# A change to a kernel

A Trainium2 kernel in Tile. Each change is traced through the code before it is run; then its result is given, and at the end why.

## The inputs

From the reference program:

~~~python
D_MODEL = 2048
BATCH = 1
SEQ = 256
DEPTH = 1
POOL_WIDTH = D_MODEL // 4
POOL_WINDOWS = (2, 4, 8, 16)
N_POOL_GROUPS = len(POOL_WINDOWS)
POOL_GROUP = POOL_WIDTH // N_POOL_GROUPS
RWKV_WIDTH = D_MODEL - POOL_WIDTH
HEAD_SIZE = 64
N_RWKV_HEADS = RWKV_WIDTH // HEAD_SIZE
DECAY_LORA = 64
AAA_LORA = 64
GATE_LORA = 224
RWKV_IN = 3 * RWKV_WIDTH + DECAY_LORA + AAA_LORA + GATE_LORA
IN_WIDTH = POOL_WIDTH + RWKV_IN
D_FF = 5632
MACARON_WEIGHT = 0.5
N_SUBLAYERS = 3
N_MOD = 3
NORM_EPS = 1e-6
LN_X_EPS = 1e-5 * HEAD_SIZE
kernel_name = 'hybrid_pool_rwkv7_macaron_block'
_drawn_inputs = setup_inputs
def setup_inputs(seed: int = 0) -> dict:
    key = jax.random.key(seed)
    ks = jax.random.split(key, 32)
    f32 = jnp.float32
    L, D = DEPTH, D_MODEL
    def nrm(k, shape, scale):
        return jax.random.normal(k, shape, f32) * scale
    return {
        'x': nrm(ks[0], (BATCH, SEQ, D), 1.0),
        'c': nrm(ks[1], (BATCH, D), 1.0),
        'w_ada': nrm(ks[2], (L, D, N_SUBLAYERS * N_MOD * D), 0.1 * D ** -0.5),
        'b_ada': nrm(ks[3], (L, N_SUBLAYERS * N_MOD * D), 0.02),
        'norm_pre': 1.0 + nrm(ks[4], (L, N_SUBLAYERS, D), 0.05),
        'norm_post': 1.0 + nrm(ks[5], (L, N_SUBLAYERS, D), 0.05),
        'ffn1_w_gate': nrm(ks[6], (L, D, D_FF), D ** -0.5),
        'ffn1_w_up': nrm(ks[7], (L, D, D_FF), D ** -0.5),
        'ffn1_w_down': nrm(ks[8], (L, D_FF, D), D_FF ** -0.5),
        'w_in': nrm(ks[9], (L, D, IN_WIDTH), D ** -0.5),
        'mu_shift': jax.random.uniform(ks[10], (L, RWKV_IN), f32, 0.0, 1.0),
        'pool_w': nrm(ks[11], (L, N_POOL_GROUPS, POOL_GROUP, POOL_GROUP), POOL_GROUP ** -0.5),
        'pool_scale': 1.0 + nrm(ks[12], (L, POOL_WIDTH), 0.1),
        'w0': jax.random.uniform(ks[13], (L, RWKV_WIDTH), f32, -6.0, 1.0),
        'w2': nrm(ks[14], (L, DECAY_LORA, RWKV_WIDTH), 0.1 * DECAY_LORA ** -0.5),
        'a0': nrm(ks[15], (L, RWKV_WIDTH), 0.1),
        'a2': nrm(ks[16], (L, AAA_LORA, RWKV_WIDTH), 0.5 * AAA_LORA ** -0.5),
        'g2': nrm(ks[17], (L, GATE_LORA, RWKV_WIDTH), GATE_LORA ** -0.5),
        'k_k': 0.85 + nrm(ks[18], (L, RWKV_WIDTH), 0.05),
        'k_a': 1.0 + nrm(ks[19], (L, RWKV_WIDTH), 0.05),
        'r_k': nrm(ks[20], (L, N_RWKV_HEADS, HEAD_SIZE), 0.1),
        'lnx_w': 1.0 + nrm(ks[21], (L, RWKV_WIDTH), 0.05),
        'lnx_b': nrm(ks[22], (L, RWKV_WIDTH), 0.02),
        'w_out': nrm(ks[23], (L, D, D), D ** -0.5),
        'ffn2_w_gate': nrm(ks[24], (L, D, D_FF), D ** -0.5),
        'ffn2_w_up': nrm(ks[25], (L, D, D_FF), D ** -0.5),
        'ffn2_w_down': nrm(ks[26], (L, D_FF, D), D_FF ** -0.5),
    }
def setup_inputs(seed=0):
    import zlib
    import numpy as np
    out = dict(_drawn_inputs(seed))
    spreads = {}
    factors = {'w2': 8.0, 'k_k': 2.977, 'lnx_b': 5.743}
    for name, (base, spread) in spreads.items():
        noise = np.random.default_rng([zlib.crc32(name.encode()), seed]).standard_normal(out[name].shape)
        drawn = base * np.exp(spread * noise) if base else spread * noise
        out[name] = jnp.asarray(drawn.astype(out[name].dtype))
    for name, factor in factors.items():
        out[name] = (out[name] * factor).astype(out[name].dtype)
    return out
~~~

## The kernel

This version passes the check below. Parts that the changes do not touch are left out, as marked.

~~~python
from contextlib import ExitStack, nullcontext
import numpy as np
import concourse.bacc as bacc
import concourse.bass as bass
import concourse.tile as tile
from concourse import mybir
from concourse.bass_utils import run_bass_kernel_spmd
F32 = mybir.dt.float32
F32R = mybir.dt.float32r
AF = mybir.ActivationFunctionType
ALU = mybir.AluOpType
PSUM = bass.MemoryType.PSUM
P = 128
T = 256
D = 2048
KD = D // P
# ... lines 17 to 21 left out
MERGE = 4
# ... lines 23 to 30 left out
R = 1536
NP = R // P
RWKV_IN = 3 * R + 64 + 64 + 224
C = 64
NC = T // C
# ... lines 36 to 41 left out
def constant_pack():
    p, f = np.arange(P)[:, None], np.arange(P)[None, :]
    q, j = p % C, np.arange(C)[None, :]
    same = (p // C == f // C).astype(np.float32)
# ... lines 46 to 50 left out
    parts = {
# ... lines 52 to 65 left out
class Block:
    def __init__(self, ctx, tc, I, out):
        self.ctx, self.tc, self.nc, self.I, self.out = ctx, tc, tc.nc, I, out
# ... lines 69 to 81 left out
    def tile(self, pool, shape, dt=F32, tag=None, **kw):
        return pool.tile(shape, dt, tag=tag, name=self.name(tag), **kw)
    def constants(self):
        nc, const = self.nc, self.const
        width = sum(w for _, w in CONST_LAYOUT)
        ct = self.tile(const, [P, width], tag="consts")
        nc.sync.dma_start(ct[:, :P + 32], self.I["consts"][:, :P + 32])
        self.consts = ct
        at = 0
# ... lines 91 to 93 left out
        self.ones = self.tile(const, [P, P], tag="ones")
# ... lines 95 to 99 left out
    def load_columns(self, groups, psum):
# ... lines 101 to 115 left out
        for items, used in sets:
            st = self.work()[:, 0, :P]
# ... lines 118 to 120 left out
            ps = self.tile(psum, [P, 512], tag="mm")[:, :P]
# ... lines 122 to 137 left out
        for off, take, ct, at in self.col[key]:
# ... lines 139 to 142 left out
        for off, take, ct, at in self.col[key]:
# ... lines 144 to 146 left out
    def load(self, w, kt0, nkt, c0, nc_, tag="raw", bufs=None):
        raw = self.tile(self.raws, [P, nkt, nc_], tag=tag, **({"bufs": bufs} if bufs else {}))
        self.nc.sync.dma_start(
            raw, w[kt0 * P:(kt0 + nkt) * P, c0:c0 + nc_].rearrange("(k p) c -> p k c", p=P))
        return raw
    def split(self, raw, into=None):
        nc = self.nc
        shape = list(raw.shape)
        hi, lo = into(shape) if into else [self.tile(self.split_pool, shape, F32R, tag=t) for t in ("hi", "lo")]
        with self.tc.high_priority() if self.gates else self.tc.high_priority(self.split_ahead):
            a = nc.scalar.copy(hi, raw)
            d = nc.vector.tensor_tensor(lo, raw, hi.bitcast(F32), ALU.subtract)
        if self.gates:
            for op, gate in zip((a, d), self.gates.pop(0)):
                self.after(op, gate, "urgency")
        return hi, lo
    def mm3(self, ps, hi, lo, x, start, stop):
        nc = self.nc
# ... lines 165 to 170 stand in the diff
            if len(vs) == 1:
                tasks += [[(vs[0], c0, 512) for c0 in (h * 1024, h * 1024 + 512)] for h in range(2)]
            else:
                for q, (k0, n) in enumerate(FIRST_BLOCKS):
                    tasks.append([(v, k0 * P, n * P) for v in vs])
                    self.ada_end[vs, q] = 4 * len(tasks)
            self.ada_end[vs] = 4 * len(tasks)
        self.ada_tasks = [(cols, k0) for cols in tasks for k0 in range(0, KD, 4)]
        self.ada_pos = 0
        self.mod = self.tile(self.const, [P, 9, KD], tag="mod")
    def ada_step(self, psum):
        nc = self.nc
        if self.ada_pos == len(self.ada_tasks):
            return
        cols, k0 = self.ada_tasks[self.ada_pos]
# ... lines 186 to 192 stand in the diff
        for kk in range(k0, k0 + 4, per):
            raw = self.tile(self.raws, [P, per, 2, width], tag="ada", bufs=self.ada_bufs)
            w = self.I["w_ada"][kk * P:(kk + per) * P, :].rearrange("(k p) c -> p k c", p=P)
            if (v0, c0 + width) == (v1, c1):
                nc.sync.dma_start(raw.rearrange("p k j c -> p k (j c)"), w[:, :, v0 * D + c0:v0 * D + c0 + 2 * width])
            else:
                for j, (v, c, _) in enumerate(cols):
                    nc.sync.dma_start(raw[:, :, j, :], w[:, :, v * D + c:v * D + c + width])
            for i in range(per):
                ck = self.csilu[:, kk + i:kk + i + 1]
                if kk + i == 0:
# ... lines 204 to 209 stand in the diff
            if v0 != v1:
                for i in range(2 * n):
                    nc.tensor.matmul(ps[:, i:i + 1], acc[:, i // n, i % n * P:(i % n + 1) * P], self.ones[:, :1],
                                     start=True, stop=True)
            else:
                flip = self.tile(self.raws, [P, 2 * width], tag="ada", bufs=self.ada_bufs)
                nc.vector.transpose(flip, acc.rearrange("p j c -> p (j c)"))
                sums = self.tile(self.small, [P, 2 * n, 4], tag="sums")
                nc.vector.tensor_reduce(sums.rearrange("p k q -> p (k q)"), flip.rearrange("p (b t) -> p b t", t=32),
                                        mybir.AxisListType.X, ALU.add)
                for q in range(4):
                    nc.tensor.matmul(ps[32 * q:32 * q + 32, :], self.quads, sums[:, :, q], start=True, stop=True)
            for j, (v, c, _) in enumerate(cols):
                for a, m, ap in self.columns("b_ada", v * KD + c // P, n):
                    nc.vector.tensor_tensor(self.mod[:, v, c // P + a:c // P + a + m], ps[:, j * n + a:j * n + a + m],
                                            ap, ALU.add)
    def ada_finish(self, upto, psum):
        while self.ada_pos < self.ada_end[upto]:
            self.ada_step(psum)
# ... lines 229 to 252 left out
        self.ln_exp(out, out, AF.Exp, scale=-0.5)
# ... lines 254 to 257 left out
        return self.tile(self.small, [P, 1], tag="row", bufs=32)
# ... lines 259 to 274 left out
    def pre_rows(self, tt, k0, n):
        cs = slice(k0 * P, (k0 + n) * P)
        return self.nc.scalar.activation(self.y[:, tt, cs], self.x[:, tt, cs], AF.Copy, scale=self.rpre[tt])
    def pre_block(self, s, k0, n, psum, gates=False):
# ... lines 279 to 285 left out
            ps = self.tile(psum, [P, 512], tag="mm").rearrange("p (k t) -> p k t", k=2)
# ... lines 287 to 312 left out
    def post_begin(self, s, weight, more, psum, rows, junk):
        nc = self.nc
        g = self.tile(self.small, [P, KD], tag="gpost")
        for a, n, ap in self.columns("norm_post", s * KD, KD):
            nc.vector.scalar_tensor_tensor(g[:, a:a + n], self.mod[:, 3 * s + 2, a:a + n], 1.0, ap,
                                           ALU.add, ALU.mult)
        if weight != 1.0:
            nc.vector.tensor_scalar(g, g, weight, None, ALU.mult)
        ps = self.tile(psum, [P, 512], tag="mm")
        nc.tensor.transpose(ps[:KD, :P], g, self.ident)
        flat = self.tile(self.small, [KD, P], tag="grow", bufs=1)
        nc.vector.tensor_copy(flat, ps[:KD, :P])
        dram = self.tile(self.dram, [D], tag="g")
        nc.scalar.dma_start(dram.rearrange("(k p) -> k p", p=P), flat)
        for h, row in enumerate(rows):
            nc.scalar.dma_start(row, dram[h * 1024:(h + 1) * 1024].partition_broadcast(P))
        self.post_g, self.junk, self.more = rows, junk, more
        self.stats = self.tile(self.small, [P, 2, 3, 5], tag="stats")
        self.base, self.chain = {}, ([], [])
    def post_rows(self, cb, tt, c0, n, y, total=None):
        nc = self.nc
        cs = slice(cb * 512 + c0, cb * 512 + c0 + n)
# ... lines 335 to 338 left out
        st = lambda i: self.stats[:, tt, i, piece:piece + 1]
# ... lines 340 to 422 left out
    def post_zz(self, tt):
        self.rzz[tt] = self.row()
        return self.nc.vector.tensor_scalar(self.rzz[tt], self.stats[:, tt, 2, 4:5], self.base[tt][:, 2:3], self.rpost[tt],
                                            ALU.add, ALU.mult)
    def post_new(self, tt):
        self.up[tt] = self.row()
        return self.nc.vector.tensor_scalar(self.up[tt], self.rzz[tt], self.xz[tt], self.rpost[tt], ALU.add, ALU.mult)
    def pre_rsqrt(self, tt):
        parts = self.rsqrt_row(self.up[tt], *self.xbias[tt], 1.0 / D)
        self.rpre[tt] = parts[0]
        return parts
    def post_update(self, tt, k0, n):
        cs = slice(k0 * P, (k0 + n) * P)
        x = self.x[:, tt, cs]
        return self.nc.vector.scalar_tensor_tensor(x, self.y[:, tt, cs], self.rpost[tt], x, ALU.mult, ALU.add)
    def rows_mm(self, ps, tt, hi, lo, x, start, stop):
        nc = self.nc
        ts = slice(tt * P, (tt + 1) * P)
# ... lines 441 to 459 stand in the diff
                    held.append(piece)
                    continue
                for b in range(len(parts)):
                    use(b, *piece)
# ... lines 464 to 469 stand in the diff
        nc = self.nc
        for q, (b0, bn) in enumerate(blocks):
            block(b0, bn)
            for i, (w, c0, n, outs, parts) in enumerate(loads):
                k0, kn = b0, bn
                if parts is not None and b0 + bn <= MERGE:
                    if b0 + bn < MERGE:
                        tick(q, i)
                        continue
                    k0, kn = 0, MERGE
                raw = self.load(w, k0, kn, c0, n)
                tick(q, i)
                nk = min(kn, (512 if self.gates else piece) // n)
                row, t0, t1 = outs, 0, KD - 1
                if parts is not None:
                    banks = [outs() for _ in parts]
                    row = [((2 * b + j) * P, bank[:, j, :], j == 0, j == 1) for b, bank in enumerate(banks)
                           for j in range(2)]
                    t0, t1 = k0, k0 + kn - 1
                for pc in range(0, kn, nk):
                    hi, lo = self.split(raw[:, pc:pc + nk, :])
                    for off, ps, first, last in row:
                        for k in range(nk):
                            kt = k0 + pc + k
                            cs = slice(off, off + P)
                            self.mm3(ps, hi[:, k, cs], lo[:, k, cs], self.hT[:, kt],
                                     first and kt == t0, last and kt == t1)
                if parts is not None:
                    for part, bank in zip(parts, banks):
                        if k0 == 0:
# ... lines 500 to 506 stand in the diff
        acts = []
        bank = lambda: self.tile(mm, [P, 2, T], tag="mm")
        pair = lambda dt: self.tile(actp, [P, 2, 2, T], dt, tag="act")
        def tick(more=True):
            nonlocal chunk
            chunk += 1
            if more and int(chunk / every) > int((chunk - 1) / every):
                self.ada_step(mm)
        def act(gate, up, spare=False):
            nonlocal last
            s = self.tile(actp, [P, 2, T], tag="silu", bufs=2)
            last = nc.scalar.activation(s, gate, AF.Silu)
            nc.vector.tensor_tensor(s, s, up, ALU.mult)
            a = self.work_as(F32R) if spare else pair(F32R)
            nc.scalar.copy(a[:, :, 0, :], s)
            nc.vector.tensor_tensor(a[:, :, 1, :], s, a[:, :, 0, :].bitcast(F32), ALU.subtract)
            acts.extend([a[:, 0], a[:, 1]])
# ... lines 524 to 531 left out
        for i in range(0, len(spilled), 2):
            for which, w in enumerate((wg, wu)):
                parts = [a[:, :, which, :] for a in spilled[i:i + 2]]
# ... lines 535 to 541 left out
        for gi, n in enumerate(groups):
            for f in range(f0 if gi else FF_OUTER + spill, f0 + n, 2):
                pss = []
                for w in (wg, wu):
                    ps = bank()
                    pss.append(ps)
                    for kc in range(2):
                        raw = self.load(w, 8 * kc, 8, f * P, 2 * P)
                        tick()
                        for pc in range(2):
                            hi, lo = self.split(raw[:, 4 * pc:4 * pc + 4, :])
                            for c in range(2):
                                for k in range(4):
                                    kt = 8 * kc + 4 * pc + k
                                    cs = slice(c * P, (c + 1) * P)
# ... lines 557 to 560 left out
            if final:
# ... lines 562 to 564 left out
                total = self.tile(actp, [P, 1024], tag="act")
                post_begin(rows, [junk[:, i, :] for i in range(2)])
            for cb in range(4):
                apart = final and cb == 3
                banks = [self.tile(mm, [P, 512], tag="mm") for _ in range(3 if apart else 2)]
                def load(kc):
                    raw = self.load(wd, f0 + 4 * kc, 4, cb * 512, 512)
                    tick(not final)
                    return raw
                def done(tt, c0, n, ps):
                    y = self.y[:, tt, cb * 512 + c0:cb * 512 + c0 + n]
                    if gi == 0:
                        nc.vector.tensor_copy(y, ps)
                    elif final:
                        t = total[:, tt * 512 + c0:tt * 512 + c0 + n]
                        self.post_rows(cb, tt, c0, n, t, lambda: nc.vector.tensor_tensor(t, y, ps, ALU.add))
                    else:
# ... lines 582 to 588 stand in the diff
        self.nc.sync.dma_start(self.x[:, tt, :], self.I["x"][tt * P:(tt + 1) * P, :])
    def store(self, tt):
        for q in range(4):
            self.post_update(tt, 4 * q, 4)
            cs = slice(q * 512, (q + 1) * 512)
            self.nc.sync.dma_start(self.out[tt * P:(tt + 1) * P, cs], self.x[:, tt, cs])
    def shift(self, out, ps, key, i):
        nc = self.nc
        nc.scalar.activation(out, ps, AF.Copy, scale=self.column("1-" + key, i))
        nc.vector.scalar_tensor_tensor(out[:, 1:], ps[:, :T - 1], self.column(key, i), out[:, 1:],
                                       ALU.mult, ALU.add)
    def dense(self, w, c0, n, x, cb):
        ps = self.tile(self.mm, [P, 2, T], tag="mm")
        for kc in range(2):
            raw = self.load(w, 8 * kc, 8, c0, n * P)
            self.tick()
            for pc in range(4):
                hi, lo = self.split(raw[:, 2 * pc:2 * pc + 2, :])
                for c in range(n):
                    for k in range(2):
                        kt = 8 * kc + 2 * pc + k
                        cs = slice(c * P, (c + 1) * P)
# ... lines 611 to 618 left out
    def mixer(self, ctx):
        nc, tc, I = self.nc, self.tc, self.I
        pool = lambda name, bufs, **kw: ctx.enter_context(tc.tile_pool(name=name, bufs=bufs, **kw))
        self.chunks, self.every = 0, ADA_MIXER
        self.mm = pool("mmx", 2, space=PSUM)
        self.pa = pool("pa", 1, space=PSUM)
        self.w1 = pool("w1", 1)
        self.w2p = pool("w2p", 2)
        self.split_pool = pool("splitx", 4)
        self.gp = pool("gp", 3)
        self.work = lambda: self.tile(self.gp, [P, 4, T], tag="G")
        w_in = I["w_in"]
# ... lines 631 to 636 left out
        def lora(i, ps):
            if i == 0:
                self.shift(xa, ps, "mu_shift", 36)
                last.append(nc.scalar.activation(xw[:C, :], xa[:C, :], AF.Tanh))
            else:
                key, j = (("mu_shift", 37), ("mu_tail", 0))[i - 1]
                t = self.tile(self.small, [P, T], tag="t1", bufs=4)
                self.shift(t, ps, key, j)
                last.append(nc.scalar.activation(xg[:, i - 1, :], t, AF.Sigmoid))
# ... lines 646 to 658 stand in the diff
                                     (352 - P, banks[1][:, 0, :], True, True)], None)]
        for which in range(3):
            loads.append((w_in, POOL_WIDTH + which * R, 2 * P,
                          [(i * P, banks[2 + which][:, i, :], i == 0, i == 1) for i in range(2)], None))
        self.outer(BLOCKS, loads, lambda k0, n: self.next_block(1, k0, n, self.mm), lambda q, i: self.tick() if q >= 3 else None, 512)
        for i in range(3):
            lora(i, banks[i // 2][:, i % 2, :])
        self.use_ln_exp(last)
        self.xw, self.xa, self.xg = xw, xa, xg
        for i in range(2):
            for which in range(3):
                take(which, i, banks[2 + which][:, i, :])
        for g in range(NP // 2):
            lw = self.load_lora(g)
            if g:
                for which in range(3):
                    self.dense(w_in, POOL_WIDTH + which * R + g * 2 * P, 2, self.hT,
# ... lines 676 to 683 stand in the diff
            self.dense(w_in, h * 2 * P, 2, self.hT, lambda i, ps: self.pool_branch(2 * h + i, ps))
        for k in range(KD):
            y = self.yT[:, k, :]
            nc.scalar.copy(self.hT[:, k, 0, :], y)
            nc.vector.tensor_tensor(self.hT[:, k, 1, :], y, self.hT[:, k, 0, :].bitcast(F32), ALU.subtract)
        self.ada_finish((5,), self.mm)
        self.every = ADA_OUT
        rows = [self.tile(self.gp, [P, 1024], tag="G") for _ in range(2)]
# ... lines 692 to 710 stand in the diff
        pw = self.tile(self.w2p, [P, P], tag="pool_w", bufs=1)
        nc.sync.dma_start(pw, self.I["pool_w"][i])
        work = self.tile(self.gp, [P, 2, NC, P], tag="G").rearrange("p a c t -> p (a c t)")
        u, *s = [work[:, n * (PAD + T):(n + 1) * (PAD + T)] for n in range(3)]
        for t in [u] + s:
            nc.vector.memset(t[:, :PAD], 0.0)
        nc.scalar.copy(u[:, PAD:], ps)
        cur, step = u, 1
        while step < win:
            nxt = s[0] if cur is not s[0] else s[1]
            nc.vector.tensor_tensor(nxt[:, PAD:], cur[:, PAD:], cur[:, PAD - step:PAD + T - step], ALU.add)
            cur, step = nxt, 2 * step
        pooled = s[0] if cur is not s[0] else s[1]
        head, rest = slice(PAD, PAD + 16), slice(PAD + 16, PAD + T)
# ... lines 725 to 727 left out
        po = self.tile(self.pa, [P, 512], tag="sa")[:, :T]
        nc.tensor.matmul(po, pw, pooled[:, PAD:], start=True, stop=True)
        nc.scalar.activation(self.yT[:, i, :], po, AF.Copy, scale=self.column("pool_scale", i))
    def load_lora(self, g):
        nc, I = self.nc, self.I
        cs = slice(g * 2 * P, (g + 1) * 2 * P)
        w2 = self.tile(self.w2p, [C + 1, 2 * P], tag="lw2")
        a2 = self.tile(self.w2p, [P, 2 * P], tag="la2")
        g2 = self.tile(self.w2p, [P, 2, 2 * P], tag="lg2")
        nc.sync.dma_start(w2[:C, :], I["w2"][:, cs])
        nc.sync.dma_start(w2[C:C + 1, :], I["w0"][cs].rearrange("(n p) -> n p", n=1))
        nc.sync.dma_start(a2[C:, :], I["a2"][:, cs])
        nc.sync.dma_start(g2[:, 0, :], I["g2"][:P, cs])
# ... lines 741 to 747 stand in the diff
        hs = (slice(0, C), slice(C, P))
        t1 = lambda: self.tile(self.small, [P, T], tag="t1", bufs=4)
        sa = lambda: self.tile(self.pa, [P, 512], tag="sa")
        ga = lambda: self.tile(self.pa, [P, 512], tag="ga")
        ch = lambda t: t.rearrange("p (c t) -> p c t", c=NC)
        ps = sa()
        for tt in range(2):
            nc.tensor.matmul(ps[:, tt * P:(tt + 1) * P], self.xw[:, tt * P:(tt + 1) * P], w2[:, cs],
                             start=True, stop=True)
        nc.tensor.matmul(ps[:, T:], a2[C:, cs], self.xa[C:, :], start=True, stop=True)
        e = self.tile(self.w2p, [P, 2 * T], tag="sig", bufs=1)
        self.ln_exp(e[:, :T], ps[:, :T], AF.Exp, scale=-1.0)
        self.ln_exp(e[:, T:], ps[:, T:], AF.Exp, scale=-1.0, bias=self.column("-a0", j))
# ... lines 761 to 766 stand in the diff
        ps = sa()
        L, ns = ps[:, :T], ps[:, T:]
        for tt in range(2):
            nc.tensor.matmul(L[:, tt * P:(tt + 1) * P], sg[:, tt * P:(tt + 1) * P], self.tri, start=True, stop=True)
        nc.tensor.matmul(ns, self.blocks, sq, start=True, stop=True)
        W = self.tile(self.w2p, [P, NC, C + 1], tag="W")
        nc.vector.memset(W[:, :, 0:1], 1.0)
        self.ln_exp(W[:, :, 1:], ch(L), AF.Exp)
        Wi = self.tile(self.w2p, [P, T], tag="Wi", bufs=1)
        self.ln_exp(Wi, L, AF.Exp, scale=-1.0)
        n2, nrm = t1(), t1()
        nc.vector.tensor_scalar(n2, ns, 1e-24, None, ALU.max)
        self.rsqrt(nrm, None, n2, sq, None, None)
        kk = self.tile(self.w2p, [P, T], tag="kk", bufs=1)
        nc.vector.scalar_tensor_tensor(kk, k, k_k, nrm, ALU.mult, ALU.mult)
# ... lines 782 to 818 stand in the diff
        zb = lambda: self.tile(self.pa, [P, 512], tag="zb")
        ch = lambda t: t.rearrange("p (c t) -> p c t", c=NC)
        NB = C // B
        blk = lambda t: t.rearrange("p c (b t) -> p c b t", b=NB)
        bm = self.bmask.unsqueeze(1).unsqueeze(3).broadcast_to([P, NC, NB, B])
        ex = self.tile(self.w2p, [P, NC, NB, B], tag="pm")
        nc.vector.tensor_tensor(ex, blk(T1), bm, ALU.mult)
        comp = self.tile(self.w1, [P, NC, B], tag="comp")
        nc.vector.tensor_reduce(comp, ex.rearrange("p c b t -> p c t b"), mybir.AxisListType.X, ALU.add)
        dg = self.tile(self.w2p, [P, NC, B, B], tag="pm")
        nc.vector.tensor_tensor(dg, comp.unsqueeze(2).broadcast_to([P, NC, B, B]),
                                self.imask.unsqueeze(1).unsqueeze(3).broadcast_to([P, NC, B, B]), ALU.mult)
# ... lines 831 to 836 stand in the diff
            n = B - 1 - s_
            tmp = self.tile(self.w1, [P, NC, B], tag="xt")
# ... lines 839 to 844 stand in the diff
        for c, h in units:
            nc.tensor.matmul(ps[hs[h], c], ZX[hs[h], c, 1], self.eye[hs[h]], start=True, stop=True)
# ... lines 847 to 858 stand in the diff
                nc.tensor.matmul(ps[hs[h], c, 1], pm[hs[h], c], ZX[hs[h], c, 1], start=True, stop=True)
            ZX = self.tile(self.w2p, [P, NC, 2, C], tag="ZX")
            if n < 4:
                nc.scalar.copy(ZX, ps)
# ... lines 863 to 868 stand in the diff
        ps = pb()[:, :NC * H].rearrange("p (c t) -> p c t", c=NC)
        for c, h in units:
            nc.tensor.matmul(ps[dn[h], c], T1[up[h], c, H:], ZX[up[h], c, 0, :H], start=True, stop=True)
# ... lines 872 to 900 stand in the diff
        G, ar, X, SV, S0, bt, W = (st[n] for n in ("G", "ar", "X", "SV", "S0", "bt", "W"))
        hs = (slice(0, C), slice(C, P))
        sb = lambda n: self.tile(self.pa, [P, 512], tag="sb")[:, :n]
        t2 = lambda: self.tile(self.w2p, [P, T], tag="t2", bufs=3)
        yp = self.tile(self.pa, [P, 512], tag="y")[:, :T]
        for c in range(NC):
            ps = sb(C)
            for h in range(2):
                q = hs[1 - h] if c == 0 else slice(0, P)
# ... lines 910 to 935 stand in the diff
        nc.tensor.matmul(ps, self.blocks, sq, start=True, stop=True)
        var, inv = t2(), t2()
        self.rsqrt(inv, ps, var, sq, 1.0 / C, LN_EPS)
        nc.vector.scalar_tensor_tensor(inv, yp, self.column("lnx_w", j), inv, ALU.mult, ALU.mult)
        nc.vector.scalar_tensor_tensor(inv, inv, self.column("lnx_b", j), st["bv"], ALU.add, ALU.add)
        ps = sb(T)
# ... lines 942 to 947 stand in the diff
        self.y = self.tile(self.big, [P, 2, D], tag="y")
        self.yT = self.y.rearrange("p t (k c) -> p (t k) c", c=T)
        self.hT = self.tile(self.big, [P, KD, 2, T], F32R, tag="hT")
        self.col = {}
        vec = lambda *names: [(n, I[n]) for n in names]
        self.csilu = self.tile(self.const, [P, KD], tag="csilu")
        nc.scalar.activation(self.csilu[:, :1], self.eps, AF.Silu)
        self.load_columns(vec("c"), mm)
        for a, n, ap in self.columns("c", 0, KD):
# ... lines 957 to 967 left out
        for tt in range(2):
            self.pre_begin(tt)
    def begin_rest(self, mm):
        nc, I = self.nc, self.I
# ... lines 972 to 975 left out
    def phase(self, ctx, raws, split, ada_bufs, split_ahead=0):
# ... lines 977 to 979 left out
        self.raws = ctx.enter_context(tc.tile_pool(name=self.name("raws"), bufs=raws))
        if split:
            self.split_pool = ctx.enter_context(tc.tile_pool(name=self.name("split"), bufs=split))
    def ffn_pools(self, ctx):
        tc = self.tc
        self.phase(ctx, 4, 4, 4)
        work = ctx.enter_context(tc.tile_pool(name=self.name("work"), bufs=2))
        self.work = lambda: self.tile(work, [P, 4, T], tag="work")
        self.work_as = lambda dt: self.tile(work, [P, 2, 2, T], dt, tag="work")
        mm = ctx.enter_context(tc.tile_pool(name=self.name("mm"), bufs=8, space=PSUM))
        return mm, ctx.enter_context(tc.tile_pool(name=self.name("act"), bufs=8))
    def run(self):
        I = self.I
        self.constants()
        with ExitStack() as ph:
            mm, actp = self.ffn_pools(ph)
            self.begin(mm)
            def block(k0, n):
                q = [b[0] for b in FIRST_BLOCKS].index(k0)
                self.ada_finish(((1, 0), q), mm)
                for tt in range(2):
                    self.pre_rows(tt, k0, n)
                self.pre_block(0, k0, n, mm)
            def tick(q, i):
                if q == len(FIRST_BLOCKS) - 1:
                    if i == 0:
                        self.begin_rest(mm)
                elif i in TICKS:
# ... lines 1008 to 1014 stand in the diff
        with ExitStack() as ph:
            mm, actp = self.ffn_pools(ph)
            def block(k0, n):
                self.next_block(2, k0, n, mm)
# ... lines 1019 to 1025 stand in the diff
FLAT = {"c", "b_ada", "norm_pre", "norm_post", "mu_shift", "pool_scale", "w0", "a0", "k_k", "k_a", "r_k",
        "lnx_w", "lnx_b"}
def host_layout(inputs):
    arrays = {}
    for n in NAMES:
        a = np.asarray(inputs[n])[0]
        arrays[n] = np.ascontiguousarray(a.reshape(-1) if n in FLAT else a)
    arrays["consts"] = constant_pack()
    return arrays
def kernel(**inputs):
    arrays = host_layout(inputs)
    nc = bacc.Bacc("TRN2", target_bir_lowering=False, num_devices=1)
    I = {n: nc.dram_tensor(f"in_{n}_dram", a.shape, F32, kind="ExternalInput").ap() for n, a in arrays.items()}
    out = nc.dram_tensor("out_0_dram", (T, D), F32, kind="ExternalOutput").ap()
    with tile.TileContext(nc) as tc, ExitStack() as ctx:
        Block(ctx, tc, I, out).run()
    r = run_bass_kernel_spmd(nc, [{f"in_{n}_dram": a for n, a in arrays.items()}], core_ids=[0])
    return np.asarray(r.results[0]["out_0_dram"]).reshape(1, T, D)
~~~

## The check

Each version is built for the chip and then run in the instruction-level simulator with its race detector on. The run must end, and the outputs must be finite and agree with the reference within bounds. A version can fail by a data race, a semaphore race, a deadlock, NaN or inf, wrong values, a read of memory that it has not written, or a refusal by the build. The simulator fills memory that was never written with NaN and refuses most reads of bytes that still belong to an earlier tile. Tile gives a tile its slot at its first write; tiles of one tag take their slots in the order in which the code first writes them, while other ready work may be reordered; a deadlock over slots is found when the kernel is built.

## Change 1, to the kernel above

~~~diff
--- before.py
+++ after.py
@@ -165,6 +165,10 @@
         nc.tensor.matmul(ps, hi, x[:, 0, :], start=start, stop=False)
         nc.tensor.matmul(ps, hi, x[:, 1, :], start=False, stop=False)
         nc.tensor.matmul(ps, lo, x[:, 0, :], start=False, stop=stop)
+    def warm(self, psum, n):
+        ps = self.tile(psum, [P, 512], tag="mm")
+        for _ in range(n):
+            self.nc.tensor.matmul(ps, self.ones, self.consts[:, :512], start=True, stop=True)
     def ada_begin(self, order):
         tasks, self.ada_end = [], {}
         for vs in order:
@@ -186,7 +190,6 @@
         width = cols[0][2]
         (v0, c0, _), (v1, c1, _) = cols
         per = 512 // width
-        self.ada_pos += 1
         if k0 == 0:
             self.acc = self.tile(self.accs, [P, 2, width], tag="acc")
         acc = self.acc
@@ -204,6 +207,7 @@
                     self.later(nc.vector.tensor_scalar(acc, raw[:, i], ck, None, ALU.mult))
                 else:
                     self.later(nc.vector.scalar_tensor_tensor(acc, raw[:, i], ck, acc, ALU.mult, ALU.add))
+        self.ada_pos += 1
         if k0 == KD - 4:
             n = width // P
             ps = self.tile(psum, [P, 512], tag="mm")[:, :2 * n]
@@ -441,19 +445,26 @@
         nc.tensor.matmul(ps, x[:, 0, ts], hi, start=start, stop=False)
         nc.tensor.matmul(ps, x[:, 0, ts], lo, start=False, stop=False)
         nc.tensor.matmul(ps, x[:, 1, ts], hi, start=False, stop=stop)
-    def rows_block(self, load, nkt, per, x, banks, apart, done, more=()):
-        parts = ((0, 0, 512), (1, 0, 256), (1, 256, 256)) if apart else ((0, 0, 512), (1, 0, 512))
+    def rows_block(self, load, nkt, per, x, banks, apart, done, more=(), warm=None, wide=1):
+        parts = ((0, 0, 512), (1, 0, 256), (1, 256, 256)) if apart else [
+            (tt, 512 * h, 512) for h in range(wide) for tt in range(2)]
         held = []
         def use(b, k0, hi, lo):
             tt, c0, n = parts[b]
-            cs = slice(c0, c0 + n)
+            cs = slice(c0 % 512, c0 % 512 + n)
             for k in range(per):
                 kt = k0 + k
                 self.rows_mm(banks[b][:, :n], tt, hi[:, k, cs], lo[:, k, cs], x(kt), kt == 0, kt == nkt - 1)
-        for kc in range(nkt // 4):
+        for kc in range(nkt // 4 * wide):
             raw = load(kc)
-            for pc in range(0, 4, per):
-                k0 = 4 * kc + pc
+            for pc in range(0, 4 // wide, per):
+                k0 = 4 // wide * kc + pc
+                if wide > 1:
+                    for h in range(wide):
+                        hi, lo = self.split(raw[:, pc:pc + per, 512 * h:512 * h + 512])
+                        for b in (2 * h, 2 * h + 1):
+                            use(b, k0, hi, lo)
+                    continue
                 n = len(held) if apart and k0 >= nkt - (4 + len(more)) * per else None
                 piece = (k0, *self.split(raw[:, pc:pc + per, :], more[n] if n is not None and n < len(more) else None))
                 if n is not None:
@@ -464,6 +475,8 @@
         for b, part in enumerate(parts):
             for piece in held:
                 use(b, *piece)
+            if apart and b == len(parts) - 1 and warm:
+                self.warm(warm, 5)
             with self.tc.high_priority() if apart else nullcontext():
                 done(*part, banks[b][:, :part[2]])
     def outer(self, blocks, loads, block, tick, piece):
@@ -500,7 +513,7 @@
                             nc.scalar.copy(part, bank)
                         else:
                             nc.vector.tensor_tensor(part, part, bank, ALU.add)
-    def ffn(self, wg, wu, wd, every, mm, actp, blocks, block, outer_tick, spill, spare, groups, post_begin, post_done):
+    def ffn(self, wg, wu, wd, every, mm, actp, blocks, block, outer_tick, spill, spare, groups, post_begin, post_done, ahead):
         nc = self.nc
         chunk = 0
         last = None
@@ -582,7 +595,7 @@
                         nc.vector.tensor_tensor(y, y, ps, ALU.add)
                     if apart and c0 + n == 512:
                         post_done(tt)
-                self.rows_block(load, n, 2, lambda k: acts[k], banks, apart, done)
+                self.rows_block(load, n, 2, lambda k: acts[k], banks, apart, done, warm=mm if ahead else None)
             f0 += n
             acts = []
     def load_x(self, tt):
@@ -646,13 +659,17 @@
         state, rkv = {}, {}
         def take(which, j, ps):
             t = self.tile(self.w2p, [P, T], tag="rkv"[which], bufs=4)
-            self.shift(t, ps, "mu_shift", which * NP + j)
+            with self.tc.high_priority(1000):
+                self.shift(t, ps, "mu_shift", which * NP + j)
             rkv[j, which] = t
-        def stage(n):
+        def stage(n, extra=None):
+            runs = [extra] if extra else []
+            if n - 1 in state:
+                runs.insert(0, self.rwkv_m(n - 1, state[n - 1]))
             if n - 2 in state:
-                self.rwkv_b(n - 2, state[n - 2])
-            if n - 1 in state:
-                self.rwkv_m(n - 1, state[n - 1])
+                runs.insert(0, self.rwkv_b(n - 2, state[n - 2]))
+            while runs:
+                runs = [run for run in runs if next(run, self) is not self]
         bank = lambda tag: self.tile(self.pa, [P, 2, T], tag=tag)
         banks = [bank(t) for t in ("sa", "ga", "pb", "zb", "sb")]
         loads = [(w_in, lora0, 352, [(0, banks[0][:, 0, :], True, False), (P, banks[0][:, 1, :], False, True),
@@ -676,8 +693,9 @@
                                lambda i, ps: take(which, 2 * g + i, ps))
             for i in range(2):
                 j = 2 * g + i
-                stage(j)
-                state[j] = self.rwkv_a(j, *(rkv[j, w] for w in range(3)), lw, i)
+                new = {}
+                stage(j, self.rwkv_a(new, j, *(rkv[j, w] for w in range(3)), lw, i))
+                state[j] = new
         stage(NP)
         stage(NP + 1)
         for h in range(2):
@@ -692,19 +710,20 @@
         junk = self.tile(self.gp, [P, 2, 512], tag="G")
         self.post_begin(1, 1.0, True, self.mm, rows, [junk[:, i, :] for i in range(2)])
         row = lambda t: self.tile(self.mm if t == "mm" else self.pa, [P, 512], tag=t)
-        for q, tags in enumerate((("mm", "mm"), ("sa", "ga"), ("pb", "zb"), ("sb", "y", "mm"))):
+        for q, tags in ((0, ("mm", "mm", "sa", "ga")), (2, ("pb", "zb")), (3, ("sb", "y", "mm"))):
             banks = [row(t) for t in tags]
             if q == 3:
                 self.ada_finish((6,), self.mm)
+            w = 2 if q == 0 else 1
             def load(kc):
-                raw = self.load(I["w_out"], 4 * kc, 4, q * 512, 512)
+                raw = self.load(I["w_out"], 4 // w * kc, 4 // w, q * 512, w * 512)
                 self.tick()
                 return raw
             def done(tt, c0, n, ps):
-                self.post_rows(q, tt, c0, n, ps)
+                self.post_rows(q + c0 // 512, tt, c0 % 512, n, ps)
             place = lambda tags: lambda shape: [self.tile(self.w2p, shape, F32R, tag=t) for t in tags]
             more = [place(t) for t in (("SV", "S0"), ("ZX", "bk")) * 2]
-            self.rows_block(load, KD, 1, lambda k: self.hT[:, k], banks, q == 3, done, more)
+            self.rows_block(load, KD, 1, lambda k: self.hT[:, k], banks, q == 3, done, more, self.mm, w)
     def pool_branch(self, i, ps):
         nc, win = self.nc, POOL_WINDOWS[i]
         PAD = 16
@@ -741,7 +760,7 @@
         self.later(nc.vector.memset(g2[:32, 1, :], 0.0))
         nc.sync.dma_start(g2[32:, 1, :], I["g2"][P:, cs])
         return w2, a2, g2
-    def rwkv_a(self, j, r, k, v, lw, i):
+    def rwkv_a(self, st, j, r, k, v, lw, i):
         nc = self.nc
         w2, a2, g2 = lw
         cs = slice(i * P, (i + 1) * P)
@@ -761,6 +780,7 @@
         self.ln_exp(e, e, AF.Ln, bias=1.0)
         self.ln_exp(e, e, AF.Exp, scale=-1.0)
         sg, a = e[:, :T], e[:, T:]
+        yield
         k_k = self.column("k_k", j)
         sq = t1()
         nc.scalar.activation(sq, k, AF.Square, scale=k_k)
@@ -782,37 +802,40 @@
         kp = t1()
         nc.scalar.activation(kp, a, AF.Identity, bias=self.column("1-k_a", j), scale=self.column("k_a", j))
         nc.vector.tensor_tensor(kp, kp, k, ALU.mult)
+        yield
         ar = self.tile(self.w2p, [P, NC, 2, C], tag="ar", bufs=3)
         nc.vector.tensor_tensor(ar[:, :, 0, :], ch(kk), W[:, :, :C], ALU.mult)
         nc.vector.tensor_tensor(ar[:, :, 1, :], ch(r), W[:, :, 1:], ALU.mult)
         nc.vector.tensor_tensor(kk, kk, a, ALU.mult)
-        bk = self.tile(self.w2p, [P, NC, 2, C], tag="bk")
-        for h in range(2):
-            nc.vector.scalar_tensor_tensor(bk[hs[h], :, h, :], ch(kk)[hs[h]], -1.0, ch(Wi)[hs[h]],
-                                           ALU.mult, ALU.mult)
-            nc.vector.tensor_tensor(bk[hs[h], :, 1 - h, :], ch(kp)[hs[h]], ch(Wi)[hs[h]], ALU.mult)
+        bk = self.tile(self.w2p, [P, NC, 3, C], tag="bk")
+        nc.vector.tensor_tensor(bk[:, :, 0, :], ch(kp), ch(Wi), ALU.mult)
+        nc.scalar.copy(bk[:, :, 2, :], bk[:, :, 0, :])
+        nc.vector.scalar_tensor_tensor(bk[:, :, 1, :], ch(kk), -1.0, ch(Wi), ALU.mult, ALU.mult)
+        pairs = [[bk[hs[h], c, 1 - h:3 - h, :].rearrange("p a t -> p (a t)") for c in range(NC)] for h in range(2)]
         G = self.tile(self.gp, [P, 2, NC, P], tag="G")
         T1 = self.tile(self.w2p, [P, NC, C], tag="T1")
         gm = self.gmask.unsqueeze(1).broadcast_to([P, NC, P])
         eye = self.eye.unsqueeze(1).broadcast_to([P, NC, C])
-        for h in range(2):
+        for h in (1, 0):
             ps = ga().rearrange("p (c t) -> p c t", c=NC)
             for c in range(NC):
-                nc.tensor.matmul(ps[:, c, :], bk[hs[h], c].rearrange("p a t -> p (a t)"),
+                nc.tensor.matmul(ps[:, c, :], pairs[h][c],
                                  ar[hs[h], c].rearrange("p a t -> p (a t)"), start=True, stop=True)
             nc.vector.tensor_tensor(G[:, h], ps, gm, ALU.mult)
             nc.vector.tensor_tensor(T1[hs[h]], G[hs[h], h, :, :C], eye[hs[h]], ALU.add)
             nc.scalar.copy(G[hs[h], h, :, :C], ar[hs[h], :, 0, :])
+        yield
         rk = t1()
         nc.vector.scalar_tensor_tensor(rk, r, self.column("r_k", j), kp, ALU.mult, ALU.mult)
         ps = sa()[:, :T]
         nc.tensor.matmul(ps, self.blocks, rk, start=True, stop=True)
         bv = self.tile(self.w2p, [P, T], tag="bv", bufs=3)
         nc.vector.tensor_tensor(bv, ps, v, ALU.mult)
-        return dict(G=G, ar=ar, W=W, bv=bv, g2=g2, cs=cs, T1=T1, bk=bk, v=v)
+        st.update(G=G, ar=ar, W=W, bv=bv, g2=g2, cs=cs, T1=T1, pairs=pairs, v=v)
+        yield
     def rwkv_m(self, j, st):
         nc = self.nc
-        T1, bk, v, W = (st[n] for n in ("T1", "bk", "v", "W"))
+        T1, pairs, v, W = (st[n] for n in ("T1", "pairs", "v", "W"))
         hs = (slice(0, C), slice(C, P))
         units = [(c, h) for c in range(NC) for h in range(2)]
         pb = lambda: self.tile(self.pa, [P, 512], tag="pb")
@@ -831,6 +854,11 @@
         ps = pb()[:, :NC * B * B]
         nc.tensor.matmul(ps, self.same, dg.rearrange("p c s t -> p (c s t)"), start=True, stop=True)
         ps = ps.rearrange("p (c s t) -> p c s t", c=NC, s=B)
+        bt = self.tile(self.w2p, [P, NC, P], tag="bt")
+        tp = zb().rearrange("p (c t) -> p c t", c=NC)
+        for c, h in units:
+            nc.tensor.transpose(tp[:, c, hs[h]], pairs[h][c], self.ident[hs[h], hs[h]])
+        nc.scalar.copy(bt, tp)
         x = self.tile(self.w1, [P, NC, B], tag="x")
         nc.vector.tensor_copy(x, self.imask.unsqueeze(1).broadcast_to([P, NC, B]))
         for s_ in range(B - 1):
@@ -839,6 +867,18 @@
             nc.vector.tensor_tensor(tmp[:, :, :n], ps[:, :, s_, s_ + 1:],
                                     x[:, :, s_:s_ + 1].broadcast_to([P, NC, n]), ALU.mult)
             nc.vector.tensor_tensor(x[:, :, s_ + 1:], x[:, :, s_ + 1:], tmp[:, :, :n], ALU.add)
+        yield
+        SV = self.tile(self.w2p, [P, NC, 2, C], tag="SV")
+        S0 = self.tile(self.w2p, [P, NC, 2, C], tag="S0")
+        ps = ch(zb()[:, :T])
+        for c, h in units:
+            nc.tensor.matmul(ps[hs[1 - h], c], v[hs[h], c * C:(c + 1) * C], self.center[hs[h]], start=True, stop=True)
+        for h in range(2):
+            nc.scalar.copy(SV[hs[1 - h], :, h, :], ps[hs[1 - h]])
+            nc.scalar.copy(S0[hs[1 - h], :, h, :], ps[hs[1 - h]])
+        wc = self.tile(self.w2p, [P, NC, 1], tag="wc")
+        nc.vector.tensor_copy(wc, W[:, :, C:])
+        yield
         ZX = self.tile(self.w2p, [P, NC, 2, C], tag="ZX")
         nc.vector.tensor_tensor(blk(ZX[:, :, 1, :]), x.unsqueeze(2).broadcast_to([P, NC, NB, B]), bm, ALU.mult)
         ps = ch(pb()[:, :T])
@@ -847,12 +887,14 @@
         nc.scalar.copy(ZX[:, :, 0, :], ps)
         X = self.tile(self.w2p, [P, NC, C], tag="X")
         for n in range(LEVEL0, 5):
+            yield
             ps = ch(pb()[:, :T])
             for c, h in units:
                 nc.tensor.matmul(ps[hs[h], c], T1[hs[h], c], ZX[hs[h], c, 0], start=True, stop=True)
             pm = self.tile(self.w2p, [P, NC, C], tag="pm")
             nc.vector.tensor_tensor(pm, ps, self.lmask[:, n * C:(n + 1) * C].unsqueeze(1).broadcast_to([P, NC, C]),
                                     ALU.mult)
+            yield
             ps = zb().rearrange("p (c z t) -> p c z t", c=NC, z=2)
             for c, h in units:
                 nc.tensor.matmul(ps[hs[h], c, 0], ZX[hs[h], c, 1], pm[hs[h], c], start=True, stop=True)
@@ -863,6 +905,7 @@
             else:
                 nc.scalar.copy(ZX[:, :, 0, :], ps[:, :, 0, :])
                 nc.scalar.copy(X, ps[:, :, 1, :])
+        yield
         up = [slice(h * C, h * C + C // 2) for h in range(2)]
         dn = [slice(h * C + C // 2, (h + 1) * C) for h in range(2)]
         H = C // 2
@@ -872,29 +915,13 @@
         pm = self.tile(self.w2p, [P, NC, C], tag="pm")
         nc.scalar.copy(pm[dn[0], :, :H], ps[dn[0]])
         nc.vector.tensor_copy(pm[dn[1], :, :H], ps[dn[1]])
+        yield
         ps = zb()[:, :NC * H].rearrange("p (c t) -> p c t", c=NC)
-        for c, h in units:
+        for c, h in [(c, 1 - h) for c, h in units]:
             nc.tensor.matmul(ps[up[h], c], pm[dn[h], c, :H], X[dn[h], c, H:], start=True, stop=True)
         nc.scalar.copy(X[up[0], :, H:], ps[up[0]])
         nc.vector.tensor_copy(X[up[1], :, H:], ps[up[1]])
-        SV = self.tile(self.w2p, [P, NC, 2, C], tag="SV")
-        S0 = self.tile(self.w2p, [P, NC, 2, C], tag="S0")
-        ps = ch(pb()[:, :T])
-        for c, h in units:
-            nc.tensor.matmul(ps[hs[1 - h], c], v[hs[h], c * C:(c + 1) * C], self.center[hs[h]], start=True, stop=True)
-        for h in range(2):
-            nc.scalar.copy(SV[hs[1 - h], :, h, :], ps[hs[1 - h]])
-            nc.scalar.copy(S0[hs[1 - h], :, h, :], ps[hs[1 - h]])
-        wc = self.tile(self.w2p, [P, NC, 1], tag="wc")
-        nc.vector.tensor_copy(wc, W[:, :, C:])
-        bkw = self.tile(self.w2p, [P, NC, 2 * C], tag="bkw", bufs=1)
-        nc.vector.tensor_tensor(bkw, bk.rearrange("p c a t -> p c (a t)"),
-                                W[:, :, C:].broadcast_to([P, NC, 2 * C]), ALU.mult)
-        bt = self.tile(self.w2p, [P, NC, P], tag="bt")
-        ps = zb().rearrange("p (c t) -> p c t", c=NC)
-        for c in range(NC):
-            nc.tensor.transpose(ps[:, c, :], bkw[:, c, :], self.ident)
-        nc.vector.tensor_copy(bt, ps)
+        yield
         st.update(X=X, SV=SV, S0=S0, bt=bt, W=wc)
     def rwkv_b(self, j, st):
         nc = self.nc
@@ -910,26 +937,33 @@
                 nc.tensor.matmul(ps[hs[h]], G[q, h, c, :C], S0[q, c, h, :], start=True, stop=True)
             rh = self.tile(self.w2p, [P, C], tag="rh")
             nc.scalar.copy(rh, ps)
+            yield
             ps = sb(C)
             for h in range(2):
                 nc.tensor.matmul(ps[hs[h]], X[hs[h], c], rh[hs[h]], start=True, stop=True)
             nc.scalar.copy(SV[hs[0], c, 0, :], ps[hs[0]])
             nc.vector.tensor_copy(SV[hs[1], c, 1, :], ps[hs[1]])
+            yield
             if c < NC - 1:
+                if c:
+                    sw = self.tile(self.w2p, [P, C], tag="sw", bufs=1)
+                    for h in range(2):
+                        nc.scalar.activation(sw[hs[h], :], S0[hs[h], c, h, :], AF.Copy, scale=W[hs[h], c, :])
                 ps = sb(C)
-                for h in range(2):
+                for h in (1, 0):
                     nc.tensor.matmul(ps[hs[h]], bt[:, c, hs[h]], SV[:, c, h, :], start=True, stop=True)
                 for h in range(2):
                     if c == 0:
-                        nc.scalar.copy(S0[hs[h], 1, h, :], ps[hs[h]])
+                        nc.scalar.activation(S0[hs[h], 1, h, :], ps[hs[h]], AF.Copy, scale=W[hs[h], c, :])
                     else:
-                        nc.vector.scalar_tensor_tensor(S0[hs[h], c + 1, h, :], S0[hs[h], c, h, :],
-                                                       W[hs[h], c, :], ps[hs[h]], ALU.mult, ALU.add)
+                        nc.vector.scalar_tensor_tensor(S0[hs[h], c + 1, h, :], ps[hs[h]], W[hs[h], c, :],
+                                                       sw[hs[h], :], ALU.mult, ALU.add)
             ts = slice(c * C, (c + 1) * C)
-            for h in range(2):
+            for h in (1, 0):
                 nc.tensor.matmul(yp[hs[h], ts], SV[:, c, h, :], G[:, h, c, C:], start=True, stop=c == 0)
                 if c > 0:
                     nc.tensor.matmul(yp[hs[h], ts], S0[hs[h], c, h, :], ar[hs[h], c, 1, :], start=False, stop=True)
+            yield
         sq = t2()
         nc.scalar.activation(sq, yp, AF.Square)
         ps = sb(T)
@@ -942,6 +976,7 @@
         for kt in range(2):
             nc.tensor.matmul(ps, st["g2"][:, kt, st["cs"]], self.xg[:, kt, :], start=kt == 0, stop=kt == 1)
         nc.vector.tensor_tensor(self.yT[:, 4 + j, :], inv, ps, ALU.mult)
+        yield
     def begin(self, mm):
         nc, I = self.nc, self.I
         self.x = self.tile(self.big, [P, 2, D], tag="x")
@@ -1008,7 +1043,7 @@
                     self.ada_step(mm)
             self.ffn(I["ffn1_w_gate"], I["ffn1_w_up"], I["ffn1_w_down"], ADA_FFN1, mm, actp, FIRST_BLOCKS, block, tick,
                      FF_SPILL, (FF_SPILL + FF_OUTER) // 2 - 8, GROUPS1,
-                     lambda *a: (self.ada_finish((3,), mm), self.post_begin(0, 0.5, True, mm, *a)), lambda tt: None)
+                     lambda *a: (self.ada_finish((3,), mm), self.post_begin(0, 0.5, True, mm, *a)), lambda tt: None, True)
         with ExitStack() as ph:
             self.phase(ph, 2, 0, 2, 300)
             self.mixer(ph)
@@ -1019,7 +1054,7 @@
             self.ffn(I["ffn2_w_gate"], I["ffn2_w_up"], I["ffn2_w_down"], ADA_FFN2, mm, actp, BLOCKS,
                      block, lambda q, i: None, 0, 0, GROUPS2,
                      lambda *a: (self.ada_finish((8,), mm), self.post_begin(2, 0.5, False, mm, *a)),
-                     self.store)
+                     self.store, False)
 NAMES = ("x", "c", "w_ada", "b_ada", "norm_pre", "norm_post", "ffn1_w_gate", "ffn1_w_up", "ffn1_w_down",
          "w_in", "mu_shift", "pool_w", "pool_scale", "w0", "w2", "a0", "a2", "g2", "k_k", "k_a", "r_k",
          "lnx_w", "lnx_b", "w_out", "ffn2_w_gate", "ffn2_w_up", "ffn2_w_down")
~~~

### Trace

1. The hunks, in order.
- `warm`: a new "mm" PSUM tile and n matmuls reading `self.ones` and `self.consts[:, :512]`.
- `ada_step`: `ada_pos += 1` moves below the loop.
- `rows_block`: `warm`, `wide`; four banks when wide is 2.
- `ffn`: `ahead` passes `mm` as `warm`.
- `take`: high priority. `stage`: round-robin over the generators b(n-2), m(n-1), a(n).
- w_out loop: q = 0 covers 1024 columns, banks mm, mm, sa, ga.
- `rwkv_a`: yields; `bk` becomes [P, NC, 3, C]; `pairs`; h order (1, 0).
- `rwkv_m`: `bt` from half-partition transposes into "zb"; SV, S0, wc move up; `bkw` goes.
- `rwkv_b`: `sw`; W applied after the matmul; h orders swapped.
- `run`: `ahead` True, False.

2. `ada_pos`. `cols, k0` are read before the loop and no printed line in the loop uses `ada_pos`. The body of `later` is left out. Nothing printed changes.

3. `warm`. Is `consts[:, :512]` written? Only `ct[:, :P + 32]` is loaded in the printed line; the rest of the load is left out. `gmask`, `lmask`, `tri`, `blocks`, `center` serve the mixer from the constants, and `begin_rest` runs inside ffn1's outer tick, long before either warm. The width of the pack is not printed. Output is 512 fp32, one bank, never read. In ffn1, three banks plus one fit 8 slots. In the mixer "mm" has 2 slots; at q = 3 `banks[2]` holds one, and the other frees once its last holder has been read.

4. wide = 2. nkt = 16, per = 1: kc runs 0..7, `load` takes rows 2kc..2kc+1 over 1024 columns, [P, 2, 1024], 8 KiB as before. pc is 0, 1, so k0 = 2kc + pc covers 0..15. parts are (0,0), (1,0), (0,512), (1,512); h = 0 feeds banks 0, 1 and h = 1 banks 2, 3, with cs = 0:512 of the split piece. `done` gives cb = c0 // 512 in 0, 1. Both "mm" slots are held through q = 0 while `tick` may call `ada_step(self.mm)`; the old q = 0 held both over 4 ticks, now 8. An ada step takes an "mm" tile only when `k0 == KD - 4`, and its readers do not feed the row matmuls, so it merely waits for a `done`. Those waiting PE matmuls stand before later row matmuls in code, but Tile may reorder ready work. `ADA_OUT` is left out.

5. `bk` values. Slots are kp, kk, kp. h = 0 takes `1:3` = (kk, kp); h = 1 takes `0:2` = (kp, kk). The old h = 0 had kk in slot 0, kp in 1; h = 1 had kk in 1, kp in 0. Identical. All three slots are written on all partitions before use, and two adjacent slots merge to 128 contiguous elements.

6. `bt` values. Old: bt[t', c, p] = bk[p, c, t'] · W[p, c, C]. New: `tp[:, c, hs[h]]` is the transpose of a [64, 128] operand, filling columns hs[h] without W. In `rwkv_b` the output partition is p, so scaling by `W[hs[h], c, :]` afterwards matches: c = 0 gives ps·W; c > 0 gives ps·W + S0·W through `sw`. `ident[hs[h], hs[h]]` starts on the same partition as the data. The stt has one PSUM input; scalar and `sw` share partitions. Arithmetic holds.

7. Those transposes as neighbours on TensorE. `for c, h in units` alternates h = 0 (rows 0–63) and h = 1 (rows 64–127), and every one writes all 128 partitions of the one "zb" bank. The Trainium skill, "PSUM — Partial Sum Buffer", states that writes from different row tiles into one bank and quadrant collide, and that software must synchronise them. The columns are disjoint, so no data dependency lies between them, and Tile gives two TensorE instructions queue order only, which does not suffice across row tiles. First trip: (0,0) writes columns 0–63, (0,1) columns 64–127, quadrants 0–3 both, back to back. The old loop transposed `bkw[:, c, :]` on all 128 rows, one row tile. No printed line separates the eight.

8. Do other row-tiled matmuls share the fault? `ps[hs[h], c]` from inputs on hs[h], and the SV matmul into `ps[hs[1 - h], c]`, put each row tile in its own quadrants. In `rwkv_a` each h has its own `ga()` tile, ordered by the DVE read before the single slot is reused. The last step of `rwkv_m` reads rows 32–63 or 96–127 and writes partitions 0–31 or 64–95; distinct quadrants. `L` and `ns` use full rows; two existing cases share quadrants: `ps[:, T:]` from `a2[C:]` follows `xw` (65 rows) in one "sa" bank, and `yp` mixes full-row and half-row matmuls. Those pair a 128-row tile with a half tile; the skill's measurement names row tiles of one tiling mode, which is exactly the 64/64 pair of step 7. The existing cases therefore do not clear the new one.

9. Slots under interleaving, stage n, order b, m, a.
- G, 3 slots: b(n-2), G(n-1), new G(n): three live.
- T1, bk, 2 slots: n-1 and n; bk(n-2) died at m(n-2).
- W, 2 slots: W(n) in a's second segment needs W(n-2), released by `wc` a stage earlier.
- bt, SV, S0, X, wc, 2 slots: n-2 read by b, n-1 written by m. Fits.
- ar, bv, 3 slots: n-2, n-1, n.
- v, 4 slots: at g, `take` writes v(2g), v(2g+1) while v(2g-1) awaits m; three live.
- g2, 2 slots: `load_lora(g)` needs g2(g-2), whose last reader b(2g-3) ran in stage 2g-1.
- PSUM tags are private: sa, ga to a; pb, zb to m; sb, y to b. `tp` is copied out before the next `zb()`. t1 is used by a alone across its yields: `kp` lives to `rk`, as before.
No cycle forms.

10. Generator bookkeeping. `stage` drains all runs, so `st.update` precedes each reader; `state[j] = new` is filled. `stage(NP + 1)` runs b(11) only, since 12 is not in `state`.

11. Space. "bk" grows 1 KiB × 2, `sw` adds 256 B, `bkw` frees 2 KiB: nearly even. PSUM tags are unchanged, 2 + 6 banks.

12. Swapped h orders in `rwkv_b` write disjoint partition halves; `start=True` clears bits only in its own quadrants, and each accumulation into `yp` directly follows its start. Values stay.

13. Weighing. Arithmetic, slots and space close. The transposes of step 7 stand on printed lines and occur at the first `rwkv_m`; the `consts` read rests on an unseen load and the slot wait in step 4 on an unseen constant. The forecast is a PSUM bank conflict between row tiles.

Verdict before the run: it fails with a data race (chance of passing: 42 in 100).

### Result

The version failed with a data race.

~~~text
PsumBankConflict: PSUM bank conflict (core 0): PE WRITE(zb_1344_9107) and the earlier PE WRITE(zb_1344_9107) both use PSUM bank 5, partitions 0-31, and nothing orders them: the earlier instruction is PE instruction #6003 and engine PE is only synchronized with PE instructions through #5981. PSUM collision: two Tensor Engine matmuls from different row tiles (stationary operands at SBUF partitions 0 and 64, tiling mode 64x128) write the same PSUM bank quadrant (partitions 0-127 and 0-127) without ordering. The PE array runs different row tiles of one tiling mode concurrently; on trn2 this is NRT error 1004 (PSUM_COLLISION) at 4 or more fp32 columns per matmul and silently wrong sums at 1-2 columns.
Prior Instruction I-9108 :  PE Matmult out=[dt.float32@zb_1344_9107_set:[[512, 128], [1, 64]]] in=[dt.float32@consts_1_69_set:[[1264, 64], [1, 64]], dt.float32@bk_1331_9070_set+64:[[768, 64], [1, 128]]] start_tensor_calc=True stop_tensor_calc=True is_transpose=True tile_size=(64, 128) tile_position=(0, 0) 
Current Instruction I-9109 :  PE Matmult out=[dt.float32@zb_1344_9107_set+64:[[512, 128], [1, 64]]] in=[dt.float32@consts_1_69_set+80960:[[1264, 64], [1, 64]], dt.float32@bk_1331_9070_set+49152:[[768, 64], [1, 128]]] start_tensor_calc=True stop_tensor_calc=True is_transpose=True tile_size=(64, 128) tile_position=(64, 0) 
~~~

## Trying a fix

Step 7 found this fault: I-9108 and I-9109 are the h = 0 and h = 1 transposes of c = 0, with row tiles 0 and 64, both writing partitions 0-127 of `zb_1344_9107`. A repair must place a semaphore wait between the two halves.

~~~diff
--- before.py
+++ after.py
@@ -856,8 +856,9 @@
         ps = ps.rearrange("p (c s t) -> p c s t", c=NC, s=B)
         bt = self.tile(self.w2p, [P, NC, P], tag="bt")
-        tp = zb().rearrange("p (c t) -> p c t", c=NC)
-        for c, h in units:
-            nc.tensor.transpose(tp[:, c, hs[h]], pairs[h][c], self.ident[hs[h], hs[h]])
-        nc.scalar.copy(bt, tp)
+        for h in range(2):
+            tp = ch(zb()[:, :T])
+            for c in range(NC):
+                nc.tensor.transpose(tp[:, c, :], pairs[h][c], self.ident[hs[h], hs[h]])
+            nc.scalar.copy(bt[:, :, hs[h]], tp)
         x = self.tile(self.w1, [P, NC, B], tag="x")
         nc.vector.tensor_copy(x, self.imask.unsqueeze(1).broadcast_to([P, NC, B]))
~~~

Each half takes its own "zb" tile. The tag has one slot, so the h = 1 transposes wait for the ScalarE copy that read the h = 0 ones, as the two `ga()` tiles already do. Four transposes of 64 columns fill 256 of 512 columns; `bt` keeps its values and no space is added. The copies need nothing from later "zb" tiles, so no cycle arises. A fault elsewhere, in the wide banks or the unseen lines, may still be hidden. Chance of passing: 82 in 100.

The patched version passed the check.

The run confirms that the fault is gone; the patched version was not run on a chip. The patch cures it: with one "zb" slot, the h = 1 transposes wait for ScalarE's copy of the h = 0 half, which gives up any overlap of the two row tiles. The cause's "must place a semaphore wait between the two halves" is too strong: a bank for each row tile would also separate them.

## Why change 1 failed

The rule is in the Trainium skill, "PSUM — Partial Sum Buffer": row tiles of one tiling mode must not write one bank quadrant unsynchronized. Before the change, `bkw[:, c, :]` was transposed on all 128 rows, a single row tile. A chip would be harmed: the page reports error 1004 at 4 or more fp32 columns per matmul, and these write 64 (not run on a chip).

The trace in hindsight. Step 7 decided it, naming the first pair, its columns and its quadrants; step 8 rightly kept mixed tiling modes apart.

Step 2 rested on the unprinted `later`, step 3 on the unprinted rest of the `consts` load, step 4 on the unprinted `ADA_OUT`; step 8 inferred the 65 rows of `xw` from `w2`. The message shows a `consts` row of 1264 elements, so `[:, :512]` is in bounds. The patched version differs from the failing one only in these transposes and the copies that read them, so in the check (build and simulator) the `consts` read, the "mm" slot wait and the slot counts of step 9 are settled as harmless. The trace named no second fault, and the run showed none.

To carry over. When a change splits a full-row matmul or transpose into half-row ones, list the bank and output quadrants of each row tile. Disjoint columns in one bank do not separate them; where their output quadrants overlap, each row tile of one tiling mode needs its own bank or an explicit order.
